# FFN left-operand sums split into high and low parts before the DRAM round trip, and the down projection regrouped from three groups to two

A Trainium2 kernel in Tile, reviewed for correctness before it was run.

## The reference

~~~python
import math
import jax, jax.numpy as jnp
from jax import lax
import numpy as np
D_MODEL = 1024
BATCH = 1
SEQ = 1024
DEPTH = 1
CHUNK = 64
HEAD_DIM = 64
N_HEADS_A = 8
N_HEADS_B = 8
WIDTH_A = N_HEADS_A * HEAD_DIM
WIDTH_B = N_HEADS_B * HEAD_DIM
LEFT_CHUNKS = 8
BAND = (LEFT_CHUNKS + 1) * CHUNK
REL_CLIP = 256
N_REL = 2 * REL_CLIP + 1
SB_BLOCK = 128
D_FF = -(-8 * D_MODEL // (3 * 256)) * 256
IN_COLS = 3 * WIDTH_A + 3 * WIDTH_B + 2 * D_MODEL
DEEPNORM_ALPHA = (2 * DEPTH) ** 0.25
DEEPNORM_BETA = (8 * DEPTH) ** -0.25
LN_EPS = 1e-5
kernel_name = "hybrid_chunk_relbias_stickbreaking_deepnorm"
def layer_norm(x, g, b):
    xf = x.astype(jnp.float32)
    mu = jnp.mean(xf, axis=-1, keepdims=True)
    var = jnp.mean(jnp.square(xf - mu), axis=-1, keepdims=True)
    y = (xf - mu) * lax.rsqrt(var + LN_EPS) * g.astype(jnp.float32) + b.astype(jnp.float32)
    return y.astype(x.dtype)
def chunk_band_attention(q, k, v, rel_bias):
    B, S, H, dh = q.shape
    nc = S // CHUNK
    qc = q.reshape(B, nc, CHUNK, H, dh)
    pad = ((0, 0), (LEFT_CHUNKS * CHUNK, 0), (0, 0), (0, 0))
    kp = jnp.pad(k, pad).reshape(B, nc + LEFT_CHUNKS, CHUNK, H, dh)
    vp = jnp.pad(v, pad).reshape(B, nc + LEFT_CHUNKS, CHUNK, H, dh)
    kb = jnp.concatenate([kp[:, j:j + nc] for j in range(LEFT_CHUNKS + 1)], axis=2)
    vb = jnp.concatenate([vp[:, j:j + nc] for j in range(LEFT_CHUNKS + 1)], axis=2)
    scores = jnp.einsum('bcqhd,bckhd->bhcqk', qc, kb).astype(jnp.float32) / math.sqrt(dh)
    i = jnp.arange(CHUNK)[:, None]
    p = jnp.arange(BAND)[None, :]
    dist = LEFT_CHUNKS * CHUNK + i - p
    idx = jnp.clip(dist, -REL_CLIP, REL_CLIP) + REL_CLIP
    bias = rel_bias.astype(jnp.float32)[:, idx]
    valid = (jnp.arange(nc)[:, None] + jnp.arange(BAND)[None, :] // CHUNK - LEFT_CHUNKS) >= 0
    scores = scores + bias[None, :, None, :, :]
    scores = jnp.where(valid[None, None, :, None, :], scores, -jnp.inf)
    probs = jax.nn.softmax(scores, axis=-1).astype(v.dtype)
    out = jnp.einsum('bhcqk,bckhd->bcqhd', probs, vb)
    return out.reshape(B, S, H * dh)
def stick_breaking_attention(q, k, v):
    B, S, H, dh = q.shape
    nb = S // SB_BLOCK
    scale = 1.0 / math.sqrt(dh)
    qb = q.reshape(B, nb, SB_BLOCK, H, dh).transpose(1, 0, 2, 3, 4)
    key_pos = jnp.arange(S)
    def one_block(args):
        q_blk, blk = args
        z = jnp.einsum('bqhd,bshd->bhqs', q_blk, k).astype(jnp.float32) * scale
        t = blk * SB_BLOCK + jnp.arange(SB_BLOCK)
        causal = (key_pos[None, :] < t[:, None])[None, None]
        log_keep = jnp.where(causal, jax.nn.log_sigmoid(-z), 0.0)
        suffix = lax.cumsum(log_keep, axis=3, reverse=True) - log_keep
        log_w = jnp.where(causal, jax.nn.log_sigmoid(z) + suffix, -jnp.inf)
        w = jnp.exp(log_w).astype(v.dtype)
        return jnp.einsum('bhqs,bshd->bqhd', w, v)
    out = lax.map(one_block, (qb, jnp.arange(nb)))
    return out.transpose(1, 0, 2, 3, 4).reshape(B, S, H * dh)
def setup_inputs(seed: int = 0) -> dict:
    key = jax.random.key(seed)
    ks = jax.random.split(key, 16)
    D = D_MODEL
    x = jax.random.normal(ks[0], (BATCH, SEQ, D), jnp.float32)
    w_in = jax.random.normal(ks[1], (DEPTH, D, IN_COLS), jnp.float32) * D ** -0.5
    col_scale = jnp.concatenate([
        jnp.ones((2 * WIDTH_A,)), jnp.full((WIDTH_A,), DEEPNORM_BETA),
        jnp.ones((2 * WIDTH_B,)), jnp.full((WIDTH_B,), DEEPNORM_BETA),
        jnp.ones((2 * D,))]).astype(jnp.float32)
    w_in = w_in * col_scale
    b_gate = 0.01 * jax.random.normal(ks[2], (DEPTH, 2 * D), jnp.float32)
    rel_bias = 0.1 * jax.random.normal(ks[3], (DEPTH, N_HEADS_A, N_REL), jnp.float32)
    w_proj_a = jax.random.normal(ks[4], (DEPTH, WIDTH_A, D), jnp.float32) * WIDTH_A ** -0.5
    w_proj_b = jax.random.normal(ks[5], (DEPTH, WIDTH_B, D), jnp.float32) * WIDTH_B ** -0.5
    w_out = jax.random.normal(ks[6], (DEPTH, D, D), jnp.float32) * (D ** -0.5 * DEEPNORM_BETA)
    ln1_g = 1.0 + 0.02 * jax.random.normal(ks[7], (DEPTH, D), jnp.float32)
    ln1_b = 0.02 * jax.random.normal(ks[8], (DEPTH, D), jnp.float32)
    w_ffn_in = jax.random.normal(ks[9], (DEPTH, D, 2 * D_FF), jnp.float32) * D ** -0.5
    w_ffn_out = jax.random.normal(ks[10], (DEPTH, D_FF, D), jnp.float32) * (D_FF ** -0.5 * DEEPNORM_BETA)
    ln2_g = 1.0 + 0.02 * jax.random.normal(ks[11], (DEPTH, D), jnp.float32)
    ln2_b = 0.02 * jax.random.normal(ks[12], (DEPTH, D), jnp.float32)
    return {"x": x, "w_in": w_in, "b_gate": b_gate, "rel_bias": rel_bias,
            "w_proj_a": w_proj_a, "w_proj_b": w_proj_b, "w_out": w_out,
            "ln1_g": ln1_g, "ln1_b": ln1_b, "w_ffn_in": w_ffn_in,
            "w_ffn_out": w_ffn_out, "ln2_g": ln2_g, "ln2_b": ln2_b}
def reference(x, w_in, b_gate, rel_bias, w_proj_a, w_proj_b, w_out,
              ln1_g, ln1_b, w_ffn_in, w_ffn_out, ln2_g, ln2_b):
    B, S, D = x.shape
    split_pts = np.cumsum([WIDTH_A, WIDTH_A, WIDTH_A, WIDTH_B, WIDTH_B, WIDTH_B, D]).tolist()
    for l in range(DEPTH):
        h = x @ w_in[l]
        qa, ka, va, qb, kb, vb, ga, gb = jnp.split(h, split_pts, axis=-1)
        heads_a = lambda t: t.reshape(B, S, N_HEADS_A, HEAD_DIM)
        heads_b = lambda t: t.reshape(B, S, N_HEADS_B, HEAD_DIM)
        y_a = chunk_band_attention(heads_a(qa), heads_a(ka), heads_a(va), rel_bias[l]) @ w_proj_a[l]
        y_b = stick_breaking_attention(heads_b(qb), heads_b(kb), heads_b(vb)) @ w_proj_b[l]
        gate_a = jax.nn.sigmoid(ga + b_gate[l, :D])
        gate_b = jax.nn.sigmoid(gb + b_gate[l, D:])
        mix = (gate_a * y_a + gate_b * y_b) @ w_out[l]
        x = layer_norm(DEEPNORM_ALPHA * x + mix, ln1_g[l], ln1_b[l])
        gu = x @ w_ffn_in[l]
        g, u = jnp.split(gu, 2, axis=-1)
        ffn = (jax.nn.silu(g) * u) @ w_ffn_out[l]
        x = layer_norm(DEEPNORM_ALPHA * x + ffn, ln2_g[l], ln2_b[l])
    return x
_drawn_inputs = setup_inputs
def setup_inputs(seed=0):
    import zlib
    import numpy as np
    out = dict(_drawn_inputs(seed))
    spreads = {}
    factors = {'b_gate': 64.0,
     'rel_bias': 8.0,
     'w_proj_a': 3.309,
     'ln1_g': 2.749,
     'ln1_b': 2.86,
     'ln2_g': 7.991,
     'ln2_b': 8.159}
    for name, (base, spread) in spreads.items():
        noise = np.random.default_rng([zlib.crc32(name.encode()), seed]).standard_normal(out[name].shape)
        drawn = base * np.exp(spread * noise) if base else spread * noise
        out[name] = __import__('jax').numpy.asarray(drawn.astype(out[name].dtype))
    for name, factor in factors.items():
        out[name] = (out[name] * factor).astype(out[name].dtype)
    return out
~~~

## The kernel before

This version passed the check below.

Parts that the change does not touch are left out, as marked.

~~~python
from contextlib import ExitStack
import numpy as np
import concourse.bacc as _bacc
import concourse.bass as bass
import concourse.tile as tile
from concourse import bass_utils, mybir
from concourse.masks import make_identity
from concourse._compat import with_exitstack
F32 = mybir.dt.float32
F32R = mybir.dt.float32r
AF = mybir.ActivationFunctionType
ALU = mybir.AluOpType
PSUM = bass.MemoryType.PSUM
DRAM = bass.MemoryType.DRAM
P = 128
S = 1024
D = 1024
KT = D // P
DH = 64
N_PAIR = 4
N_REL = 513
D_FF = 2816
NF = D_FF // P
ALPHA = 2.0 ** 0.25
EPS = 1e-5
BIG = 1e30
HW = 512
LO, HI = slice(0, HW), slice(HW, 2 * HW)
LAG = 2
LEAD = ((6, 8, 9, 9, 10, 10, 11, 11, 12, 12, 13, 13), (7, 8, 9, 9, 10, 10, 11, 11, 12, 12, 13, 14))
FILL = (18, 18, 18, 18, 18, 18, 18, 34, 39, 39, 38, 38, 39, 37, 38, 38)
AHEAD = 8
SLOTS = dict(bw=9, pt=4, yt=3, qs=2, kh=2, kl=2, v=2, gt=3, kp=4, op=8, xt=16)
BANKS = dict(mm=2, sc=2, tr=3, pv=1)
@with_exitstack
def hybrid_trunk_kernel(ctx: ExitStack, tc, x, xt, w_first, w_v, w_in, b_gate, rel_bias, w_proj,
                        w_out, ln1_g, ln1_b, w_ffn_in, w_ffn_out, ln2_g, ln2_b, out):
    nc = tc.nc
    cst = ctx.enter_context(tc.tile_pool(name="cst", bufs=1))
    sml = ctx.enter_context(tc.tile_pool(name="sml", bufs=4))
    ps = ctx.enter_context(tc.tile_pool(name="ps", bufs=1, space=PSUM))
    dr = ctx.enter_context(tc.tile_pool(name="dr", bufs=1, space=DRAM))
    pool = ctx.enter_context(tc.tile_pool(name="slots", bufs=1))
    def slot(tag, name, dtype=F32):
        return pool.tile([P, 1024], dtype, tag=tag, name=name, bufs=SLOTS[tag])
    turn_of = {}
    def cycle(tags, name, dtype=F32):
        turn_of[tags] = turn_of.get(tags, -1) + 1
        return slot(tags[turn_of[tags] % len(tags)], name, dtype)
    QKV = ("qs", "kh", "kl", "v")
    def bank(tag, name):
        return ps.tile([P, HW], F32, tag=tag, name=name, bufs=BANKS[tag])
    def dram(name, n):
        return [dr.tile([P, 1024], F32, name=f"{name}{i}") for i in range(n)]
    mm = nc.tensor.matmul
    tr = nc.tensor.transpose
    dma = nc.sync.dma_start
    ident = cst.tile([P, P], F32, name="ident")
    make_identity(nc, ident)
    neghalf = cst.tile([P, 1], F32, name="neghalf")
    nc.gpsimd.memset(neghalf, -0.5)
    bg = cst.tile([P, 16], F32, name="bg")
    q_dr = [dr.tile([2 * P, S], F32, name=f"q_dr{i}") for i in range(8)]
    k_dr = [dr.tile([2 * P, S], F32, name=f"k_dr{i}") for i in range(8)]
    v_dr = [dr.tile([P, 8192], F32, name=f"v_dr{i}") for i in range(2)]
    y_dr = dram("y_dr", 8)
    g_dr = dram("g_dr", 16)
    m_dr = dram("m_dr", 8)
    x1_dr = dram("x1_dr", 8)
    GROUPS = ((0, 3), (3, 7), (7, 11))
    ORDER = (1, 2, 5, 3, 6, 7, 4)
    s_dr = [{p: dr.tile([P, (q1 - q0) * HW], F32, name=f"s_dr{g}_{p}") for p in ORDER}
            for g, (q0, q1) in enumerate(GROUPS)]
    rel_dr = dr.tile([8, 896], F32, name="rel_dr")
    def split(dst_h, dst_l, src):
        return (nc.scalar.copy(dst_h, src),
                nc.vector.tensor_tensor(dst_l, src, dst_h.bitcast(F32), ALU.subtract))
    def mm3(acc, pairs):
        n = len(pairs)
        i = 0
        for lh, ll, rh, rl in pairs:
            mm(acc, lh, rh, start=(i == 0), stop=False)
            mm(acc, lh, rl, start=False, stop=False)
            i += 1
            mm(acc, ll, rh, start=False, stop=(i == n))
    def prep_left(W, nm, src, tag="op", raw="gt"):
        L = W["L"] = slot(raw, f"wL{nm}")
        dma(L, src)
        W["hl"] = split_w(L, f"wl{nm}", tag)
    def split_w(raw, nm, tag):
        h = slot(tag, f"{nm}h", F32R)
        l = slot(tag, f"{nm}l", F32R)
        split(h, l, raw)
        return h, l
    def prep_right(W, nm, src, tag, tag_a=None):
        W["R"] = slot("gt", f"wR{nm}")
        dma(W["R"], src)
        right_sums_b(W, nm, tag)
        right_sums_a(W, nm, tag_a or tag)
    def right_sums_b(W, nm, tag):
        sub = ALU.subtract
        L, R = W["L"], W["R"]
        ta = slot("kp", f"ta{nm}")
        tb = slot("kp", f"tb{nm}")
        nc.vector.tensor_tensor(ta[:, LO], R[:, LO], L[:, LO], sub)
        nc.vector.tensor_tensor(tb[:, LO], R[:, HI], ta[:, LO], sub)
        nc.vector.tensor_tensor(tb[:, HI], L[:, HI], tb[:, LO], sub)
        W["hb"] = split_w(tb, f"wb{nm}", tag)
        W["ta"] = ta
    def right_sums_a(W, nm, tag):
        R, ta = W["R"], W["ta"]
        nc.vector.tensor_tensor(ta[:, HI], R[:, HI], R[:, LO], ALU.subtract)
        W["ha"] = split_w(ta, f"wa{nm}", tag)
    def prep_last(W, nm, tag):
        c = slot(tag, f"wc{nm}", F32R)
        split(c[:, LO], c[:, HI], W["R"][:, HI])
        W["c"] = c
    def product(acc, W, ops, p, first):
        if p == 3:
            wh, wl = W["c"][:, LO], W["c"][:, HI]
        else:
            key, half = {1: ("hl", LO), 2: ("hl", HI), 5: ("ha", LO), 7: ("ha", HI),
                         6: ("hb", LO), 4: ("hb", HI)}[p]
            wh, wl = W[key][0][:, half], W[key][1][:, half]
        for kt in range(4):
            ks = slice(kt * P, (kt + 1) * P)
            rh, rl = ops[p][kt]
            for i, (lw, rx) in enumerate(((wh, rh), (wh, rl), (wl, rh))):
                mm(acc, lw[:, ks], rx, start=(first and kt == i == 0),
                   stop=(kt == 3 and i == 2), skip_group_check=not first)
    added = []
    def pair_steps(nm, W, ops, c, done, xtag="mm"):
        st = {}
        def begin(key, tag, p):
            st[key] = bank(tag, f"{key}{nm}")
            product(st[key], W, ops, p, True)
        def add(dst, src):
            added[:] = [nc.vector.tensor_tensor(dst, src, dst, ALU.add)]
        def p1():
            begin("sx", xtag, 1)
            nc.scalar.copy(c("11"), st["sx"])
        def p2():
            begin("sy", "sc", 2)
            add(c("11"), st["sy"])
            done("11", None)
        def p6():
            product(st["sx"], W, ops, 6, False)
            nc.scalar.copy(c("12"), st["sx"])
        def p5():
            begin("sz", "sc", 5)
            nc.scalar.copy(c("22"), st["sz"])
        def p7():
            product(st["sx"], W, ops, 7, False)
            add(c("22"), st["sx"])
            done("22", None)
        def p3():
            product(st["sz"], W, ops, 3, False)
            add(c("12"), st["sz"])
            done("12", None)
        def p4():
# ... lines 161 to 167 left out
    V_AT = 5
    work.insert(V_AT, ("v",))
    N_GATE, N_SQUASHED = 5, 4
# ... lines 171 to 174 left out
    def right(i):
        prep_right(Wa[i], f"p{i}", w_in[work[i][3]], "op")
        prep_last(Wa[i], f"p{i}", "kp")
    sops = {}
    s_tags = iter(["bw"] * 9 + ["pt"] * 4 + ["yt"] * 3)
    for kt in range(4):
        for nm in ("s24", "s13"):
# ... lines 182 to 188 left out
    warm = cst.tile([P, 256], F32, name="warm")
    nc.vector.memset(warm, 0.0)
    warm_ps = bank("mm", "warm")
    for _ in range(4):
        mm(warm_ps[:, 0:256], warm[:, 0:P], warm, start=True, stop=True)
    xh, xl = [], []
    for k in range(KT):
        xh.append(slot("xt", f"xh{k}", F32R))
        xl.append(slot("xt", f"xl{k}", F32R))
    w0raw = [slot("gt", f"w0raw{n}") for n in range(2)]
    w0hl = [[slot("op", f"w0{p}{n}", F32R) for p in "hl"] for n in range(2)]
    def x_in(ks, cs):
        for k in ks:
            dma(xraw[k][:, cs], xt[int(cs == HI), k])
    def split_x(k, cs):
        return split(xh[k][:, cs], xl[k][:, cs], x_part(k, cs))
    def in_order(instructions):
        for ins in instructions:
# ... lines 207 to 211 left out
    for j in range(4):
        cs = (LO, HI)[j % 2]
        in_order(split(*(t[:, cs] for t in w0hl[j // 2]), w0raw[j // 2][:, cs]))
        for k in (2 * j, 2 * j + 1):
            in_order(split_x(k, LO))
# ... lines 217 to 219 left out
    def s_sums(kt):
        a_lo, a_hi, b_lo, b_hi = (x_part(k, cs) for k in (kt, kt + 4) for cs in (LO, HI))
        s24 = slot("kp", f"s24_{kt}")
        put = nc.vector.tensor_tensor
        put(b_hi, a_hi, b_hi, ALU.add)
        put(s24[:, LO], b_hi, a_lo, ALU.subtract)
        put(s24[:, HI], b_lo, s24[:, LO], ALU.subtract)
        put(b_lo, a_lo, a_hi, ALU.subtract)
        split(*sops["s24", kt], s24)
    def s13_split(kt, cs, src):
        split(*(t[:, cs] for t in sops["s13", kt]), x_part(kt + 4, src))
    def s_op(nm, half):
        return [tuple(t[:, half] for t in sops[nm, kt]) for kt in range(4)]
# ... lines 233 to 244 left out
    def store_hl(d, hi, lo):
        parts = d.rearrange("(p n) c -> n p c", n=2)
        for n, t in enumerate((hi.bitcast(F32), lo)):
            dma(parts[n], t)
    def project_plain(i):
        pair = work[i][1]
        accs = {(side, half.start): bank("pv" if side and half == HI else "tr",
                                         f"plain{side}_{half.start}")
                for half in (LO, HI) for side in range(2)}
        def part(side, half, k, first, last):
            o = (k // 2 % 2) * HW + side * 2 * P + (k % 2) * P
            wh, wl = (t[:, o:o + P] for t in w0hl[k // 4])
            for n, (lw, rx) in enumerate(((wh, xh), (wh, xl), (wl, xh))):
# ... lines 258 to 320 left out
    def v_prepare(p):
        put, sub = nc.vector.tensor_tensor, ALU.subtract
        v_ops[p] = []
        for h in range(2):
            X, U, Z, Y = (v_src[n][h] for n in range(4))
# ... lines 326 to 386 left out
    def aside_work(i):
# ... lines 388 to 391 left out
        if i >= len(work) - 9:
            store_proj(i - len(work) + 9)
    def run_pairs(steps, left, right, also=lambda i: None, first=2, aside=lambda i: None,
                  then=lambda: None, wide=None, then_right=None):
        n = len(steps)
# ... lines 397 to 419 left out
    def begin_w(srcs, name, raw, hl, lo_eng, in_turn=False):
        r = raw(f"wr_{name}")
        srcs = srcs if isinstance(srcs, list) else [(slice(0, 1024), srcs)]
        for cs, src in srcs:
            ins = dma(r[:, cs], src)
            if in_turn:
                tc.keep_in_program_order(ins)
        def end(tied=False, rest=None):
            hi = hl(f"wh_{name}", F32R)
            lo = hl(f"wl_{name}", F32R)
            def part(cs):
                for ins in (nc.scalar.copy(hi[:, cs], r[:, cs]),
                            lo_eng.tensor_tensor(lo[:, cs], r[:, cs], hi[:, cs].bitcast(F32),
# ... lines 433 to 469 left out
    def gate(i, w, half_way, freed=None):
        gt = slot("gt", f"gate{i}")
        acc = [bank("mm", f"gps{i}_{hf}") for hf in range(1 if freed is None else 2)]
        def part(hf, k):
            ks = slice(k * P, (k + 1) * P)
            for j, (lw, rx) in enumerate(((w[0], xh), (w[0], xl), (w[1], xh))):
# ... lines 476 to 550 left out
    def load_v(hd):
# ... lines 552 to 555 left out
        dma(hd["v"].bitcast(F32), src[:, n % 8])
    def scores(name, hd, b, c0, n):
        q = hd["qs"][:, b * P:(b + 1) * P]
        ksl = slice(b * P + c0, b * P + c0 + n)
# ... lines 560 to 568 left out
    def rel_bias_tile(hd):
# ... lines 570 to 572 left out
        dma(braw[:, 0:640],
            bass.AP(tensor=src.tensor, offset=src.offset, ap=[[1, P], [1, 640]]))
        def end(tied=True):
            bias = hd["bias"] = slot("kp", f"bias{head}")
            ins = nc.scalar.activation(bias[:, 0:640], braw[:, 0:640][:, ::-1], AF.Copy, scale=-1.0)
# ... lines 578 to 587 left out
    def soft_block(hd, b, s):
# ... lines 589 to 591 left out
        st = sml.tile([P, 4], F32, name=f"st_{nm}", tag="st", bufs=8)
# ... lines 593 to 636 left out
    def value_steps(hd, g, wt):
# ... lines 638 to 644 left out
        for i, kb in enumerate(kbs):
# ... lines 646 to 659 left out
            def mult(i=i, kb=kb, lo_q=lo_q, n=n, pts=pts):
# ... lines 661 to 668 left out
                if last:
# ... lines 670 to 679 left out
                    else:
# ... lines 681 to 685 left out
                        dma(other[r, gs], both[(DH, 0)[h]:(P, DH)[h], gs])
                        def add():
                            nc.gpsimd.tensor_tensor(yt[r, gs], yt[r, gs], yv[r, gs], ALU.add)
                            if h == 1 and g == 1:
# ... lines 690 to 809 left out
    def begin_wo(name, raws, tag):
        ends = [begin_w((wt_dr if name in wt_dr else wo_src)[name][j], f"o{name}_{j}", of(raw),
                        of(tag), nc.vector, True) for j, raw in enumerate(raws)]
        def end():
            wo[name] = [end_j(True) for end_j in ends]
        return end
# ... lines 816 to 908 left out
    def more_acc(tag):
        tt = len(acc_t)
        acc_t.append(slot(tag, f"acc{tt}"))
        dma(acc_t[tt], x[tt * P:(tt + 1) * P, :])
    def m_op(p, kt):
        if p in (1, 2):
# ... lines 915 to 921 left out
    def high(c):
        t = m_high[c] = cycle(QKV, f"mo{c}", F32R)
        split(t[:, LO], t[:, HI], m_raw[c][:, HI])
    for n, c in enumerate((6, 7, 5, 4, 2, 3, 1, 0)):
        if n % 2 == 0:
            w = next_w
            if n < 6:
                next_w = begin_proj(1, (2, 1, 0)[n // 2])()
        gB = slot("kp", f"gB{c}")
        dma(gB, g_dr[2 * c + 1])
        squash(gB, c, 1)
        if c in kept:
            mA = kept[c]
        else:
            mA = slot("op", f"mA{c}")
            dma(mA, m_dr[c])
        for hf, cs in enumerate((LO, HI)):
            acc = bank(("sc", "mm")[hf], f"yBps{c}_{hf}")
            mm3(acc, [(w[0][:, ks], w[1][:, ks], yh[4 + k][:, cs], yl[4 + k][:, cs])
                      for k, ks in ((k, slice((c % 2) * HW + k * P, (c % 2) * HW + (k + 1) * P))
                                    for k in range(4))])
            nc.vector.tensor_tensor(gB[:, cs], acc, gB[:, cs], ALU.mult)
            nc.vector.tensor_tensor(mA[:, cs], gB[:, cs], mA[:, cs], ALU.add)
        m_raw[c] = mA
        if c < 4:
# ... lines 947 to 950 left out
        else:
            g = m_first[c - 4]
            split(g[:, quarter(0)], g[:, quarter(1)], mA[:, quarter(0)])
            high(c)
        if n == 0:
            end_21()
        elif n == 3:
            more_acc("pt")
            more_acc("pt")
        elif n == 6:
            end_t2 = begin_wo("t2", ("gt", "gt"), "op")
    end_t2()
    end_t1 = begin_wo("t1", ("gt", "bw"), "op")
    end_t3 = begin_wo("t3", ("gt", "gt"), "op")
    ops_22 = [slot("xt", f"m22{q}", F32R) for q in "hl"]
    split(*ops_22, raw_22)
    more_acc("pt")
    def bcast(src, t):
        dma(t, bass.AP(tensor=src.tensor, offset=src.offset, ap=[[0, P], [1, D]]))
        return t
    def layer_norm(t, g, b, name, quick, done=lambda cs: None, n_st=2, cuts=(LO, HI),
                   late_low=False):
        st = sml.tile([P, 24], F32, name=f"bn_{name}", tag="bn")
        mv = sml.tile([P, 3], F32, name=f"mv_{name}", tag="mv")
        w = D // n_st
        for j in range(n_st):
            at = (j + late_low * n_st // 2) % n_st * w
            nc.vector.bn_stats(st[:, 6 * j:6 * j + 6], t[:, at:at + w])
            if j == 0:
                nc.vector.tensor_scalar(st[:, 2:3], st[:, 2:3], EPS * D, None, ALU.add)
        nc.vector.bn_aggr(mv[:, 0:2], st[:, 0:6 * n_st])
        nc.gpsimd.tensor_tensor(mv[:, 2:3], mv[:, 1:2], neghalf, ALU.pow)
        nc.vector.scalar_tensor_tensor(t, t, mv[:, 0:1], g, ALU.subtract, ALU.mult)
        if quick:
            for cs in cuts:
                nc.vector.scalar_tensor_tensor(t[:, cs], t[:, cs], mv[:, 2:3], b[:, cs],
                                               ALU.mult, ALU.add)
                done(cs)
        else:
            nc.scalar.activation(t, t, AF.Copy, scale=mv[:, 2:3])
            nc.gpsimd.tensor_tensor(t, t, b, ALU.add)
            done(slice(0, D))
    ops_1 = {p: [] for p in range(1, 8)}
    x1raw, x1low, ops_21 = [], [], []
    def x1_operands(hf, acc_t, kts=range(4)):
        for kt in kts:
            tps = []
            for k in (kt, kt + 4):
                tp = bank("tr", f"x1ps{hf}_{k}")
                for j in range(4):
                    ins = tr(tp[:, j * P:(j + 1) * P],
                             acc_t[4 * hf + j][:, k * P:(k + 1) * P], ident)
                    if j == k == 0:
                        tc.keep_in_program_order(ins)
                tps.append(tp)
            if hf == 0:
                raw = slot("op", f"x1raw{kt}")
                for i in range(2):
                    o = slot("xt", f"x1A1{i}_{kt}", F32R)
                    part = raw[:, (LO, HI)[i]]
                    nc.scalar.copy(part, tps[i])
                    split(o[:, LO], o[:, HI], part)
                    ops_1[1 + i].append((o[:, LO], o[:, HI]))
                x1raw.append(raw)
            else:
                low = slot("kp", f"x1low{kt}")
                for i, (o, to) in enumerate(((cycle(QKV, f"x1A21_{kt}", F32R), ops_21),
                                             (slot("pt", f"x1A22_{kt}", F32R), ops_1[4]))):
                    part = low[:, (LO, HI)[i]]
                    nc.scalar.copy(part, tps[i])
                    split(o[:, LO], o[:, HI], part)
                    to.append((o[:, LO], o[:, HI]))
                x1low.append(low)
        if hf == 0:
            return
        put, sub = nc.vector.tensor_tensor, ALU.subtract
        def split_two(src, pa, pb, tags, kt):
            h = cycle(tags, f"x1S{pa}{pb}h_{kt}", F32R)
            l = cycle(tags, f"x1S{pa}{pb}l_{kt}", F32R)
            split(h, l, src)
            ops_1[pa].append((h[:, LO], l[:, LO]))
            ops_1[pb].append((h[:, HI], l[:, HI]))
        for kt in range(4):
            raw, low = x1raw[kt], x1low[kt]
            put(low[:, HI], low[:, LO], low[:, HI], ALU.add)
            put(low[:, LO], raw[:, LO], low[:, LO], sub)
            put(raw[:, LO], low[:, HI], raw[:, LO], sub)
            put(raw[:, HI], raw[:, HI], raw[:, LO], sub)
            split_two(raw, 6, 3, ("xt",), kt)
        for kt in range(4):
            split_two(x1low[kt], 7, 5, QKV, kt)
    g1 = bcast(ln1_g, slot("kp", "ln1g"))
    b1 = bcast(ln1_b, slot("kp", "ln1b"))
    Wf = [dict() for _ in range(NF)]
    def left_f(f):
        prep_left(Wf[f], f"f{f}", w_ffn_in[f], "bw" if f == 2 else "op")
    def right_f(f):
        prep_right(Wf[f], f"f{f}", w_ffn_in[NF + f], "bw")
        if f > 1:
            prep_last(Wf[f], f"f{f}", "op")
    def plain_half(half, x1, between=lambda: None):
        accs = []
        for key, tag in (("hl", "mm"), ("hr", "sc")):
            accs.append(bank(tag, f"plain{key}_{half.start}f"))
            wh, wl = Wf[0][key]
            mm3(accs[-1], [(wh[:, k * P:(k + 1) * P], wl[:, k * P:(k + 1) * P], *x1[k])
                           for k in (0, 4, 1, 5, 2, 6, 3, 7)])
            if key == "hl":
                between()
        gt0, h0 = first_h
        nc.scalar.activation(gt0[:, half], accs[0], AF.Silu)
        nc.vector.tensor_tensor(h0[:, half], accs[1], gt0[:, half], ALU.mult)
    def plain_rest():
        plain_half(HI, ops_21 + ops_1[4])
        h_tiles[0] = first_h[1]
    def up_steps(f):
        tl = {}
        def c(name):
            if name == "12":
                if "h" not in tl:
                    tl["h"] = cycle(("yt", "yt", "yt", "bw"), f"h{f}")
                return tl["h"][:, LO]
            if "t" not in tl:
                tl["t"] = slot(("yt", "yt", "bw")[f] if f < 3 else "kp", f"gt{f}")
            return tl["t"][:, LO if name == "11" else HI]
        def done(name, acc):
            if name == "11":
                nc.scalar.activation(c("11"), c("11"), AF.Silu)
            elif name == "12":
                nc.vector.tensor_tensor(c("12"), c("12"), c("11"), ALU.mult)
            elif name == "21":
                h = tl["h"]
                nc.scalar.activation(h[:, HI], acc, AF.Silu)
                nc.vector.tensor_tensor(h[:, HI], h[:, HI], c("22"), ALU.mult)
                h_tiles[f] = h
                if f % 2:
                    pieces.extend(left_sums(f // 2))
        return pair_steps(f"f{f}", Wf[f], ops_1, c, done, "pv" if f == 2 else "mm")
    h_tiles, pieces = {}, []
    def left_sums(q):
        g = next(g for g, (q0, q1) in enumerate(GROUPS) if q0 <= q < q1)
        i = q - GROUPS[g][0]
        a, b = h_tiles.pop(2 * q), h_tiles.pop(2 * q + 1)
        def out(p, src):
            return lambda: dma(s_dr[g][p][:, i * HW:(i + 1) * HW], src)
        def put(dst, in0, in1, op):
            return lambda: nc.gpsimd.tensor_tensor(dst, in0, in1, op)
        a_lo, a_hi, b_lo, b_hi = a[:, LO], a[:, HI], b[:, LO], b[:, HI]
        return [out(1, a_lo), out(4, b_hi),
                put(b_hi, a_hi, b_hi, ALU.add), put(a_hi, a_lo, a_hi, ALU.subtract),
                out(5, b_hi), put(a_lo, b_hi, a_lo, ALU.subtract), out(2, b_lo),
                out(7, a_hi), put(b_lo, b_lo, a_lo, ALU.subtract), out(6, a_lo), out(3, b_lo)]
    def next_piece(i):
        for _ in range(2):
            if pieces:
                pieces.pop(0)()
    taken = []
    def take_in(tt, cs, acc, scale=ALPHA):
        t = acc_t[tt][:, cs]
        taken[:] = [nc.vector.scalar_tensor_tensor(t, t, scale, acc, ALU.mult, ALU.add)]
        tc.keep_in_program_order(taken[0])
    def norm_1(tt):
        layer_norm(acc_t[tt], g1, b1, f"1_{tt}", True, cuts=(slice(0, D),))
        dma(x1_dr[tt], acc_t[tt])
    bx, by = {}, {}
    for p in (1, 2, 6, 5, 7, 3, 4):
        first = p in (1, 2, 5)
        name = {1: "11", 2: "21", 3: "22", 4: "t4", 5: "t1", 6: "t2", 7: "t3"}[p]
        t0, cs, scale = {1: (0, LO, ALPHA), 2: (0, LO, 1.0), 6: (0, HI, ALPHA), 5: (2, HI, ALPHA),
                         3: (0, HI, 1.0), 7: (2, HI, 1.0), 4: (2, LO, ALPHA)}[p]
        for j in range(2):
            accs = by if p in (2, 5, 3) else bx
            if first:
                accs[j] = bank({1: "mm", 2: "sc", 5: "tr"}[p], f"ops{p}_{j}")
            for kt in range(4):
                lh, ll = (t[:, j * P:(j + 1) * P] for t in m_op(p, kt))
                wh, wl = wo_op(name, kt)
                for n, (a, b) in enumerate(((lh, wh), (lh, wl), (ll, wh))):
                    mm(accs[j], a, b, start=(first and kt == n == 0), stop=(kt == 3 and n == 2),
                       skip_group_check=True)
            take_in(t0 + j, cs, accs[j], scale)
            if p in (3, 4):
                norm_1(t0 + j)
        if p == 1:
            high(last_c)
            end_t1()
            end_22 = begin_wo("22", ("gt", "bw"), "xt")
        elif p == 2:
            more_acc("pt")
        elif p == 6:
            end_t3()
            end_t4 = begin_wo("t4", ("gt", "gt"), "op")
        elif p == 5:
            end_22()
            end_12 = begin_wo("12", ("gt", "bw"), "xt")
            for _ in range(3):
                more_acc("yt")
        elif p == 7:
            end_t4()
        elif p == 3:
            more_acc("bw")
    end_12()
    for hf, cs in enumerate((LO, HI)):
        for tt in range(4, 8):
            acc = bank(("sc", "mm")[tt > 5], f"ops{tt}_{hf}")
            o = (tt - 4) * P
            pairs = []
            for blk in range(2):
                for kt in range(4):
                    t = m_high[(kt + 4, kt)[blk]]
                    pairs.append((t[:, o:o + P], t[:, HW + o:HW + o + P],
                                  *wo_op(f"{blk + 1}{hf + 1}", kt)))
            mm3(acc, pairs)
            take_in(tt, cs, acc)
            if hf == 0 and tt == 4:
                with tc.issue_after(taken[0].ins):
                    left_f(0)
                    R0 = slot("gt", "wRf0")
                    dma(R0, w_ffn_in[NF])
                    Wf[0]["hr"] = split_w(R0, "wrf0", "bw")
                    left_f(1)
                    right_f(1)
            if hf == 1:
                norm_1(tt)
                if tt < 6:
                    x1_operands(0, acc_t, ((1, 2), (3,))[tt - 4])
        if hf == 0:
            left_f(2)
            x1_operands(0, acc_t, (0,))
    first_h = []
    def second_half():
        x1_operands(1, acc_t)
        first_h.extend(slot("yt", n) for n in ("gt0", "h0"))
    plain_half(LO, ops_1[1] + ops_1[2], second_half)
    prep_last(Wf[1], "f1", "op")
    run_pairs([up_steps(f) for f in range(1, NF)], lambda i: left_f(i + 1) if i > 1 else None,
              lambda i: right_f(i + 1), first=2, aside=next_piece, then=plain_rest)
    acc_t = [slot("op", f"x1_{tt}") for tt in range(8)]
    raw_tags = ((("gt",) * 3, ("kp",) * 3), (("yt",) * 3 + ("bw",), ("gt",) * 3 + ("pt",)),
                (("kp",) * 4, ("yt",) * 3 + ("bw",)))
    RIGHT = ("bw",) * 4 + QKV * 2
    steps = [(g, p) for g in range(len(GROUPS)) for p in ORDER]
    raw, left_raw, lefts, rights = {}, {}, {}, {}
    def load_acc(tts):
        for tt in tts:
            dma(acc_t[tt], x1_dr[tt])
    def load_right(g, side):
        q0 = GROUPS[g][0]
        raw[g, side] = [slot(tag, f"wd{side}_{q0 + i}") for i, tag in enumerate(raw_tags[g][side])]
        for i, t in enumerate(raw[g, side]):
            dma(t, w_ffn_out[q0 + i, side])
    def load_left(s):
        g, p = steps[s]
        n = GROUPS[g][1] - GROUPS[g][0]
        parts = left_raw[s] = []
        for i in range(0, n, 2):
            w = min(2, n - i) * HW
            t = slot("xt", f"sr{g}_{p}_{i}")
            dma(t[:, 0:w], s_dr[g][p][:, i * HW:i * HW + w])
            parts += [t[:, c:c + HW] for c in range(0, w, HW)]
    def left_piece(s, i):
        g, p = steps[s]
        src = left_raw[s][i]
        o = slot("xt", f"sl{g}_{p}_{i}", F32R)
        nc.scalar.copy(o[:, LO], src)
        nc.gpsimd.tensor_tensor(o[:, HI], src, o[:, LO].bitcast(F32), ALU.subtract)
        lefts.setdefault(s, []).append(o)
    def right_piece(s, i):
        g, p = steps[s]
        sub, put = ALU.subtract, nc.vector.tensor_tensor
        L, R = raw[g, 0][i], raw[g, 1][i] if p not in (1, 2) else None
        if p == 5:
            put(L[:, LO], R[:, LO], L[:, LO], sub)
        elif p == 3:
            nc.gpsimd.tensor_tensor(R[:, LO], R[:, HI], R[:, LO], sub)
        elif p == 6:
            put(R[:, HI], R[:, HI], L[:, LO], sub)
        elif p == 4:
            put(L[:, HI], L[:, HI], R[:, HI], sub)
        t, cs = {1: (L, LO), 2: (L, HI), 5: (L, LO), 3: (R, HI), 6: (R, HI), 7: (R, LO),
                 4: (L, HI)}[p]
        o = cycle(RIGHT, f"wd{g}_{p}_{i}", F32R)
        split(o[:, LO], o[:, HI], t[:, cs])
        rights.setdefault(s, []).append(o)
    def prepare(s):
        g = steps[s][0]
        todo = []
        for i in range(GROUPS[g][1] - GROUPS[g][0]):
            todo.append(lambda i=i: right_piece(s, i))
            todo.append(lambda i=i: left_piece(s, i))
        return todo
    def take_down(g, p, j, acc, cs):
        t = acc_t[j + 4 * (p in (5, 7, 4))]
        part = slice((p in (5, 7, 3, 6)) * HW + cs.start, (p in (5, 7, 3, 6)) * HW + cs.stop)
        if g == 0 and p in (1, 5, 3, 4):
            nc.vector.scalar_tensor_tensor(t[:, part], t[:, part], ALPHA, acc[:, cs],
                                           ALU.mult, ALU.add)
        else:
            nc.vector.tensor_tensor(t[:, part], acc[:, cs], t[:, part], ALU.add)
    load_right(0, 0)
    load_left(0)
    load_left(1)
    load_acc(range(4))
    load_right(0, 1)
    for piece in prepare(0):
        piece()
    bx, by = [None] * 4, [None] * 4
    norm2 = []
    for s, (g, p) in enumerate(steps):
        n = GROUPS[g][1] - GROUPS[g][0]
        last = g == len(GROUPS) - 1
        if s == 0:
            load_acc(range(4, 8))
        if s + 2 < len(steps):
            load_left(s + 2)
        if p == 3 and not last:
            load_right(g + 1, 0)
        if p == 7 and not last:
            load_right(g + 1, 1)
        if p == 3 and last:
            norm2 = [bcast(src, slot("pt", f"ln2{n}")) for src, n in ((ln2_g, "g"), (ln2_b, "b"))]
        todo = prepare(s + 1) if s + 1 < len(steps) else []
        accs = by if p in (2, 5, 3) else bx
        first = p in (1, 2, 5)
        for j in range(4):
            if first:
                accs[j] = bank(("tr", "tr", "tr", "pv")[j] if accs is by
                               else ("mm", "mm", "sc", "sc")[j], f"d{p}_{g}_{j}")
            end = last and p == 4 and j == 3
            ts_ = slice(j * P, (j + 1) * P)
            for cs in (slice(0, 256), slice(256, HW)) if end else (LO,):
                for i in range(n):
                    lh, ll = (lefts[s][i][:, c:c + HW][:, ts_] for c in (0, HW))
                    wh, wl = (rights[s][i][:, c:c + HW][:, cs] for c in (0, HW))
                    for k, (a, b) in enumerate(((lh, wh), (lh, wl), (ll, wh))):
                        mm(accs[j][:, cs], a, b, start=(first and i == k == 0),
                           stop=(i == n - 1 and k == 2), skip_group_check=not first)
                take_down(g, p, j, accs[j], cs)
            for _ in range(-(-len(todo) // (4 - j))):
                todo.pop(0)()
            if s < 3:
                next_piece(0)
            if last and p in (6, 4):
                tt = j + 4 * (p == 4)
                layer_norm(acc_t[tt], *norm2, f"2_{tt}", end,
                           lambda cs: dma(out[tt * P:(tt + 1) * P, cs], acc_t[tt][:, cs]),
                           4 if end else 2, late_low=end)
def granules(w):
    k, n = w.shape[0] // P, w.shape[1] // P
    return np.ascontiguousarray(w.reshape(k, P, n, P).transpose(2, 1, 0, 3).reshape(n, P, k * P))
def layout(inputs):
    arr = {n: np.asarray(a)[0] for n, a in inputs.items()}
    x = arr["x"][::-1]
    w_in = granules(arr["w_in"])
    w_first = np.stack([w_in[n].reshape(P, 4, 2 * P) for n in (0, 4)], axis=2)
    w_v = np.stack([arr["w_in"][:, c:c + HW] for c in (1024, 2560)], axis=1)
    w_v = w_v.reshape(2, 2, 2, P, 2, HW).transpose(0, 4, 1, 3, 2, 5).reshape(4, 2, P, 1024)
    w_out = arr["w_out"].reshape(2, 2, 2, P, 2, HW)[::-1].transpose(0, 4, 1, 3, 2, 5)
    w_ffn_out = arr["w_ffn_out"].reshape(NF // 2, 2, P, 2, HW).transpose(0, 3, 2, 1, 4)
    x_halves = x.T.reshape(KT, P, 2, HW).transpose(2, 0, 1, 3)
    arrs = dict(
        x=x, xt=x_halves,
        w_first=w_first.transpose(1, 0, 2, 3).reshape(4, P, HW), w_v=w_v, w_in=w_in,
        b_gate=arr["b_gate"].reshape(16, P).T,
        rel_bias=arr["rel_bias"],
        w_proj=granules(np.concatenate([arr["w_proj_a"], arr["w_proj_b"]])),
        w_out=w_out.reshape(4, 2, P, 2 * HW), ln1_g=arr["ln1_g"], ln1_b=arr["ln1_b"],
        w_ffn_in=granules(arr["w_ffn_in"]), w_ffn_out=w_ffn_out.reshape(NF // 2, 2, P, 2 * HW),
        ln2_g=arr["ln2_g"], ln2_b=arr["ln2_b"])
    return {n: np.ascontiguousarray(a) for n, a in arrs.items()}
def kernel(**inputs):
    arrs = layout(inputs)
    nc = _bacc.Bacc("TRN2", target_bir_lowering=False, num_devices=1,
                     dynamic_dma_scratch_size=1024)
    ap = {n: nc.dram_tensor(f"in_{n}_dram", a.shape, mybir.dt.from_np(a.dtype),
                            kind="ExternalInput").ap() for n, a in arrs.items()}
    o = nc.dram_tensor("out_0_dram", (1, S, D), F32, kind="ExternalOutput").ap()
    with tile.TileContext(nc) as tc:
        hybrid_trunk_kernel(tc, **ap, out=o[0])
    r = bass_utils.run_bass_kernel_spmd(
# ... lines 1331 to 1333 left out
~~~

## The change

The down projection previously loaded raw fp32 left sums and split each into float32r high and low parts on ScalarE and GpSimd as it went. This version splits each sum once in `left_sums`, stores both parts to a widened `s_dr`, and later loads them straight into `xt` tiles ready for the matmuls. With the raw staging tiles gone, the eleven contraction blocks are covered by two groups of five and six, so there are fewer passes and accumulator updates. The last output tile also gets its second half in its own PSUM bank, so its final layer norm can begin earlier.

~~~diff
--- before.py
+++ after.py
@@ -66,11 +66,11 @@
     y_dr = dram("y_dr", 8)
     g_dr = dram("g_dr", 16)
     m_dr = dram("m_dr", 8)
     x1_dr = dram("x1_dr", 8)
-    GROUPS = ((0, 3), (3, 7), (7, 11))
+    GROUPS = ((0, 5), (5, 11))
     ORDER = (1, 2, 5, 3, 6, 7, 4)
-    s_dr = [{p: dr.tile([P, (q1 - q0) * HW], F32, name=f"s_dr{g}_{p}") for p in ORDER}
+    s_dr = [{p: dr.tile([P, (q1 - q0) * 1024], F32, name=f"s_dr{g}_{p}") for p in ORDER}
             for g, (q0, q1) in enumerate(GROUPS)]
     rel_dr = dr.tile([8, 896], F32, name="rel_dr")
     def split(dst_h, dst_l, src):
         return (nc.scalar.copy(dst_h, src),
@@ -1091,20 +1091,23 @@
         g = next(g for g, (q0, q1) in enumerate(GROUPS) if q0 <= q < q1)
         i = q - GROUPS[g][0]
         a, b = h_tiles.pop(2 * q), h_tiles.pop(2 * q + 1)
         def out(p, src):
-            return lambda: dma(s_dr[g][p][:, i * HW:(i + 1) * HW], src)
+            def piece():
+                o = slot("op", f"sl{q}_{p}", F32R)
+                split(o[:, LO], o[:, HI], src)
+                dma(s_dr[g][p][:, i * 1024:(i + 1) * 1024], o.bitcast(F32))
+            return piece
         def put(dst, in0, in1, op):
-            return lambda: nc.gpsimd.tensor_tensor(dst, in0, in1, op)
+            return lambda: nc.vector.tensor_tensor(dst, in0, in1, op)
         a_lo, a_hi, b_lo, b_hi = a[:, LO], a[:, HI], b[:, LO], b[:, HI]
         return [out(1, a_lo), out(4, b_hi),
                 put(b_hi, a_hi, b_hi, ALU.add), put(a_hi, a_lo, a_hi, ALU.subtract),
                 out(5, b_hi), put(a_lo, b_hi, a_lo, ALU.subtract), out(2, b_lo),
                 out(7, a_hi), put(b_lo, b_lo, a_lo, ALU.subtract), out(6, a_lo), out(3, b_lo)]
     def next_piece(i):
-        for _ in range(2):
-            if pieces:
-                pieces.pop(0)()
+        if pieces:
+            pieces.pop(0)()
     taken = []
     def take_in(tt, cs, acc, scale=ALPHA):
         t = acc_t[tt][:, cs]
         taken[:] = [nc.vector.scalar_tensor_tensor(t, t, scale, acc, ALU.mult, ALU.add)]
@@ -1185,13 +1188,13 @@
     prep_last(Wf[1], "f1", "op")
     run_pairs([up_steps(f) for f in range(1, NF)], lambda i: left_f(i + 1) if i > 1 else None,
               lambda i: right_f(i + 1), first=2, aside=next_piece, then=plain_rest)
     acc_t = [slot("op", f"x1_{tt}") for tt in range(8)]
-    raw_tags = ((("gt",) * 3, ("kp",) * 3), (("yt",) * 3 + ("bw",), ("gt",) * 3 + ("pt",)),
-                (("kp",) * 4, ("yt",) * 3 + ("bw",)))
+    raw_tags = ((("gt",) * 3 + ("kp",) * 2, ("kp",) * 2 + ("bw",) * 3),
+                (("yt",) * 3 + ("pt",) * 2 + ("bw",), ("gt",) * 3 + ("kp",) * 3))
     RIGHT = ("bw",) * 4 + QKV * 2
     steps = [(g, p) for g in range(len(GROUPS)) for p in ORDER]
-    raw, left_raw, lefts, rights = {}, {}, {}, {}
+    raw, lefts, rights = {}, {}, {}
     def load_acc(tts):
         for tt in tts:
             dma(acc_t[tt], x1_dr[tt])
     def load_right(g, side):
@@ -1200,30 +1203,19 @@
         for i, t in enumerate(raw[g, side]):
             dma(t, w_ffn_out[q0 + i, side])
     def load_left(s):
         g, p = steps[s]
-        n = GROUPS[g][1] - GROUPS[g][0]
-        parts = left_raw[s] = []
-        for i in range(0, n, 2):
-            w = min(2, n - i) * HW
-            t = slot("xt", f"sr{g}_{p}_{i}")
-            dma(t[:, 0:w], s_dr[g][p][:, i * HW:i * HW + w])
-            parts += [t[:, c:c + HW] for c in range(0, w, HW)]
-    def left_piece(s, i):
-        g, p = steps[s]
-        src = left_raw[s][i]
-        o = slot("xt", f"sl{g}_{p}_{i}", F32R)
-        nc.scalar.copy(o[:, LO], src)
-        nc.gpsimd.tensor_tensor(o[:, HI], src, o[:, LO].bitcast(F32), ALU.subtract)
-        lefts.setdefault(s, []).append(o)
+        lefts[s] = [slot("xt", f"sl{g}_{p}_{i}", F32R) for i in range(GROUPS[g][1] - GROUPS[g][0])]
+        for i, t in enumerate(lefts[s]):
+            dma(t.bitcast(F32), s_dr[g][p][:, i * 1024:(i + 1) * 1024])
     def right_piece(s, i):
         g, p = steps[s]
         sub, put = ALU.subtract, nc.vector.tensor_tensor
         L, R = raw[g, 0][i], raw[g, 1][i] if p not in (1, 2) else None
         if p == 5:
             put(L[:, LO], R[:, LO], L[:, LO], sub)
         elif p == 3:
-            nc.gpsimd.tensor_tensor(R[:, LO], R[:, HI], R[:, LO], sub)
+            put(R[:, LO], R[:, HI], R[:, LO], sub)
         elif p == 6:
             put(R[:, HI], R[:, HI], L[:, LO], sub)
         elif p == 4:
             put(L[:, HI], L[:, HI], R[:, HI], sub)
@@ -1233,21 +1225,15 @@
         split(o[:, LO], o[:, HI], t[:, cs])
         rights.setdefault(s, []).append(o)
     def prepare(s):
         g = steps[s][0]
-        todo = []
-        for i in range(GROUPS[g][1] - GROUPS[g][0]):
-            todo.append(lambda i=i: right_piece(s, i))
-            todo.append(lambda i=i: left_piece(s, i))
-        return todo
-    def take_down(g, p, j, acc, cs):
-        t = acc_t[j + 4 * (p in (5, 7, 4))]
-        part = slice((p in (5, 7, 3, 6)) * HW + cs.start, (p in (5, 7, 3, 6)) * HW + cs.stop)
+        return [lambda i=i: right_piece(s, i) for i in range(GROUPS[g][1] - GROUPS[g][0])]
+    def take_down(g, p, t, acc, cs, dst):
         if g == 0 and p in (1, 5, 3, 4):
-            nc.vector.scalar_tensor_tensor(t[:, part], t[:, part], ALPHA, acc[:, cs],
+            nc.vector.scalar_tensor_tensor(t[:, dst], t[:, dst], ALPHA, acc[:, cs],
                                            ALU.mult, ALU.add)
         else:
-            nc.vector.tensor_tensor(t[:, part], acc[:, cs], t[:, part], ALU.add)
+            nc.vector.tensor_tensor(t[:, dst], acc[:, cs], t[:, dst], ALU.add)
     load_right(0, 0)
     load_left(0)
     load_left(1)
     load_acc(range(4))
@@ -1276,17 +1262,24 @@
             if first:
                 accs[j] = bank(("tr", "tr", "tr", "pv")[j] if accs is by
                                else ("mm", "mm", "sc", "sc")[j], f"d{p}_{g}_{j}")
             end = last and p == 4 and j == 3
-            ts_ = slice(j * P, (j + 1) * P)
-            for cs in (slice(0, 256), slice(256, HW)) if end else (LO,):
+            t = acc_t[j + 4 * (p in (5, 7, 4))]
+            acc, fresh = accs[j], first
+            for c0, c1 in ((0, 256), (256, HW)) if end else ((0, HW),):
+                if c0:
+                    acc, fresh = bank("tr", "dlast"), True
+                part = acc[:, 0:c1 - c0]
                 for i in range(n):
-                    lh, ll = (lefts[s][i][:, c:c + HW][:, ts_] for c in (0, HW))
-                    wh, wl = (rights[s][i][:, c:c + HW][:, cs] for c in (0, HW))
+                    lh, ll = (lefts[s][i][:, c + j * P:c + (j + 1) * P] for c in (0, HW))
+                    wh, wl = (rights[s][i][:, c + c0:c + c1] for c in (0, HW))
                     for k, (a, b) in enumerate(((lh, wh), (lh, wl), (ll, wh))):
-                        mm(accs[j][:, cs], a, b, start=(first and i == k == 0),
-                           stop=(i == n - 1 and k == 2), skip_group_check=not first)
-                take_down(g, p, j, accs[j], cs)
+                        mm(part, a, b, start=(fresh and i == k == 0),
+                           stop=(i == n - 1 and k == 2), skip_group_check=not fresh)
+                o = HW * (p in (5, 7, 3, 6))
+                take_down(g, p, t, acc, slice(0, c1 - c0), slice(o + c0, o + c1))
+            if last and p == 7 and j == 3:
+                take_down(g, p, t, acc, slice(256, HW), slice(256, HW))
             for _ in range(-(-len(todo) // (4 - j))):
                 todo.pop(0)()
             if s < 3:
                 next_piece(0)
~~~

## The check

The check is the build for the chip, then a run in the instruction-level simulator with its race detector on. The run must end, and the outputs must be finite and agree with the reference within bounds. The ways it can end:

A. it passes
B. a data race: two accesses to the same memory (SBUF, PSUM or DRAM) that nothing orders, a PSUM bank conflict among them
C. a semaphore race: a wait that different increments can meet, or an increment or clear that is not ordered with a wait and can change what the wait sees
D. deadlock or hang: instructions wait on each other for ever, whether the build finds the cycle, the simulator stops, or the run times out
E. NaN or inf turns up in an output or on the way
F. wrong values: finite, but they differ from the reference by more than the check allows
G. a read of memory that was never written or still holds another tile's data, or an access out of bounds
H. the build refuses the kernel: no space, an operand or instruction that the hardware rules do not allow, or a check of the builder such as low-precision accumulation
I. the chip stops the program with an error

## The review, before the run

Ordered by risk.

**`op` slots for the new pieces.** `out(p, src)` now allocates `slot("op", f"sl{q}_{p}", F32R)`, and `SLOTS` gives `op=8`. Each q yields 11 pieces, of which seven are `out` pieces needing a slot. They are queued when f is odd and `done("21", ...)` runs.

The last queueing is q = 10. It happens in the last product of f = 21, the final step given to `run_pairs`. At most a call or so of `aside=next_piece` can follow, and each call now pops one piece. About ten of the 11 pieces are therefore left for `if s < 3: next_piece(0)` in the down loop. That gives 3 × 4 = 12 pops, enough in number.

By then the tag is full. `acc_t = [slot("op", f"x1_{tt}") for tt in range(8)]` takes all eight slots. `load_acc(range(4))` writes four before the loop. `if s == 0: load_acc(range(4, 8))` writes four more, before the first `next_piece(0)`. Tiles of one tag take slots in the code's write order, so every remaining `sl10_*` is ninth or later and waits for an `acc_t` tile to be released.

The first release of an `acc_t` tile comes after its layer norm and output DMA, at `if last and p in (6, 4)`. That is group 1, p = 6, step 11. Step 11 needs these earlier results:
- Step 8 (p = 2) adds into `acc_t[0..3]`, and step 10 (p = 3) does too.
- Step 8's operand `lefts[8][5]` is DMA'd from `s_dr[1][2][:, 5*1024:6*1024]`.
- Those bytes are written only by the q = 10 piece `out(2, b_lo)`, which waits for the `op` slot.

The cycle is: `sl10_2` waits for an `acc_t` release, which waits for `norm2`, which waits for step 8, which waits for `sl10_2`. The old code did not have it, because `out` stored the `h` halves directly and took no slot. Reordering cannot break it, since the slot order within a tag is fixed. It should appear when the build schedules slots.

**Piece rate.** Two pops per call became one. Each q needs 11 pops over two pairs, so about six `aside` calls per pair are needed. The body of `run_pairs` is not shown. Seven products per pair would give 14. Too low a rate would leave parts of `s_dr` unwritten or hold `h` slots, a secondary risk.

**`op` during the up projection.** Two f's hold about six slots (`hl` two, `c` one each), and an `sl` tile lives only until its store. It looks feasible.

**`xt`.** Group 1 loads six tiles per step, two steps ahead: 18 against 16 slots. The last two wait for matmuls of the current step, which do not depend on them. Safe.

**Raw weights.** Group 0 uses gt 3, kp 4, bw 3. Group 1 uses yt 3, pt 2, bw 1, then gt 3 and kp 3. `load_right(1, 1)` waits for group 0's L and R, released by `prepare(6)`, which does not need it. Of the raw tiles and those from `RIGHT`, bw holds at most 3 + 1 + 4 = 8 of 9. `pt` holds 2 plus 2 for `norm2` = 4. Safe.

**Layout and dtype.** Store and load both use `i * 1024` in tensors of `(q1 - q0) * 1024` columns. High sits in LO and low in HI, matching `c in (0, HW)`. The bitcast DMA of a float32r tile follows `hd["v"].bitcast(F32)`. Safe.

**Last tile in PSUM.** At p = 7, j = 3 the extra `take_down` adds `acc[:, 256:512]` to `acc_t[7]`. At p = 4, `dlast` starts fresh with only product 4 for those columns. The sum is preserved. `dlast` uses a `tr` bank whose p = 5/3 accumulators are finished. Safe.

**Piece order.** `out(1, a_lo)` and `out(4, b_hi)` precede the in-place updates, as before. Moving `put` to VectorE keeps the arithmetic.

Least trust: the `slot("op", ...)` inside `piece()` when reached from the `s < 3` pops.

A 0.06, B 0.01, C 0.01, D 0.84, E 0.01, F 0.02, G 0.03, H 0.02, I 0.00

Forecast: D

## The result

The version deadlocked.

~~~text
DeadlockException: Deadlock detected!
Tile sl10_4_11180 (needed by I-11181, InstTensorCopy from kernel.py::76) is waiting for a slot of tag 'op' of pool 'slots' (bufs=8); all of that tag's slots are held by x1_0_11076, x1_1_11077, x1_2_11078, x1_3_11079, x1_4_11080, x1_5_11081, x1_6_11082, x1_7_11083.
Tile wd0_7_11476 (needed by I-11482, InstDMACopy from kernel.py::1204) is waiting for a slot of tag 'yt' of pool 'slots' (bufs=3); all of that tag's slots are held by h21_11011, wd0_5_11474, wd0_6_11475.
Tile wd1_5_5_12084 (needed by I-12085, InstTensorCopy from kernel.py::76) is waiting for a slot of tag 'qs' of pool 'slots' (bufs=2); all of that tag's slots are held by wd1_1_5_11858, wd1_2_3_11922.
Tile wd1_3_4_12176 (needed by I-12177, InstTensorCopy from kernel.py::76) is waiting for a slot of tag 'kh' of pool 'slots' (bufs=2); all of that tag's slots are held by wd1_2_4_11945, wd1_3_0_12120.
Tile wd1_3_5_12200 (needed by I-12201, InstTensorCopy from kernel.py::76) is waiting for a slot of tag 'kl' of pool 'slots' (bufs=2); all of that tag's slots are held by wd1_2_5_11968, wd1_3_1_12124.
If the tiles on a line above must be live at the same time, raise bufs= for their tag or give some of them another tag.
  line 1321, in kernel: with tile.TileContext(nc) as tc:
~~~

## The repair

A later version passed the same check. Against the failing version:

~~~diff
--- before.py
+++ after.py
@@ -1087,19 +1087,19 @@
                     pieces.extend(left_sums(f // 2))
         return pair_steps(f"f{f}", Wf[f], ops_1, c, done, "pv" if f == 2 else "mm")
     h_tiles, pieces = {}, []
     def left_sums(q):
         g = next(g for g, (q0, q1) in enumerate(GROUPS) if q0 <= q < q1)
         i = q - GROUPS[g][0]
         a, b = h_tiles.pop(2 * q), h_tiles.pop(2 * q + 1)
         def out(p, src):
             def piece():
-                o = slot("op", f"sl{q}_{p}", F32R)
+                o = slot("pt" if q == NF // 2 - 1 else "op", f"sl{q}_{p}", F32R)
                 split(o[:, LO], o[:, HI], src)
                 dma(s_dr[g][p][:, i * 1024:(i + 1) * 1024], o.bitcast(F32))
             return piece
         def put(dst, in0, in1, op):
             return lambda: nc.vector.tensor_tensor(dst, in0, in1, op)
         a_lo, a_hi, b_lo, b_hi = a[:, LO], a[:, HI], b[:, LO], b[:, HI]
         return [out(1, a_lo), out(4, b_hi),
                 put(b_hi, a_hi, b_hi, ALU.add), put(a_hi, a_lo, a_hi, ALU.subtract),
                 out(5, b_hi), put(a_lo, b_hi, a_lo, ALU.subtract), out(2, b_lo),
~~~

## Why

**The lines.** In the old code `out(p, src)` stored a half of an `h` tile directly and took no slot. The change makes each stored piece allocate one:

`o = slot("op", f"sl{q}_{p}", F32R)`

The tag has `op=8`. The down projection fills it completely with `acc_t = [slot("op", f"x1_{tt}") for tt in range(8)]`.

**Code order.** The holders come first. `load_acc(range(4))` writes four `x1` tiles before the loop, and `if s == 0: load_acc(range(4, 8))` writes the other four at the top of step 0. The waiter comes after them, in the pops under `if s < 3: next_piece(0)`.

The pieces of a q leave the list in a fixed order, `out(1, a_lo), out(4, b_hi), ...`. `sl10_4` is the second piece of q = 10, and it is the listed waiter rather than `sl10_1`. So q ≤ 9 and `sl10_1` were popped before the `x1` tiles took their slots. `sl10_4` is then the ninth claimant, and the message lists exactly `x1_0` to `x1_7` as holders. The waiting instruction is `kernel.py::76`, the `nc.scalar.copy(dst_h, src)` inside `split`.

**Why the holders never leave.** An `x1` tile is free only after its final norm and store, at `if last and p in (6, 4)`. With seven products per group, the first of these is step 11 (group 1, p = 6). Group 1 cannot get that far, for two reasons:

- **Raw weights.** `sl10_4` reads `b_hi`, the upper half of `h21`. While it waits, `h21` keeps its `yt` slot. Later in the code, at step 3, `load_right(1, 0)` asks for three `yt` slots, and `wd0_7` finds `h21`, `wd0_5` and `wd0_6` there. This is the second line of the message. Step 7 needs `wd0_7` through `right_piece(7, 2)`, so product 1 of group 1 cannot finish.
- **Left operands.** The remaining `sl10_*` pieces stand behind `sl10_4` in the tag's order. Step 8 needs the last block of `s_dr[1][2]`, which is stored only by `out(2, b_lo)` of q = 10.

So `sl10_4` waits for an `x1` slot. The `x1` tiles wait for step 11, step 11 waits for step 7, and step 7 waits for `h21` and therefore for `sl10_4`. The `qs`, `kh` and `kl` lines follow from this. Their holders are right operands of steps 7, 8 and 10 whose matmuls have not run.

**The repair.** It changes one line: `slot("pt" if q == NF // 2 - 1 else "op", ...)`. `NF // 2 - 1` is 10, the only q whose pieces reach the down loop. They now pass through the four `pt` slots, and each is free again after its store.

The other claims on `pt` in this phase come later in code. Two raw tiles are loaded at step 3 and two `ln2` tiles at step 10. The 12 pops of steps 0 to 2 cover the ten pieces left, so the pieces come first.

`h21` is then released, `wd0_7` loads, and the chain runs. This removes the cycle rather than silencing the check, and the repaired version passed. The repair contains no unrelated line. The regrouping, the VectorE moves and the `dlast` bank stayed as they were, so none of them needed changing.

**Not settled.** The body of `run_pairs` is left out, so the exact `aside` call that popped `sl10_1` is not shown. That it came before the `x1` tiles is inferred from the listed waiter. Whether draining all pieces before `load_acc` would also work was not run.

## On a chip

Nothing reaches a chip, because the build stops in slot allocation. By the code the wait is real: the split has no free `op` slot, and every holder waits for it, directly or through other tiles. Engine waits emitted in that form could never be satisfied, though no run shows this.

## The review in hindsight

The forecast was right. The deciding step was: "Tiles of one tag take slots in the code's write order, so every remaining `sl10_*` is ninth or later and waits for an `acc_t` tile to be released." It set the eight `x1` writes before the first `next_piece(0)`, then traced the first release to step 11 and back to a stored piece.

There is one flaw in the path. Under "Raw weights" the review listed group 1's `yt 3` and closed with "Safe". It did not ask what else still sat in `yt`. The call `cycle(("yt", "yt", "yt", "bw"), f"h{f}")` puts f = 21, the 21st in turn, in `yt`, and unfinished q = 10 pieces keep reading that tile. So `wd0_7` is blocked and step 7 already cannot finish, one step before the step 8 that the review named.

The review also took `sl10_2` as the waiter. The head of the queue is `sl10_4`, whose own bytes feed only the matmuls of step 13 but which stands in front of the rest. Neither point changes the cycle or the letter.

## What to carry to other kernels

When deferred work that took no slot begins to allocate one, find the last place where it can run and list who holds that tag there. If long-lived accumulators take every slot of the tag earlier in code order and the release of each depends on the deferred work's output, the build deadlocks. Count tiles carried over from the previous phase too, since an input of the blocked work keeps its own slot and can stall another tag.
